# A change to a kernel

A Trainium2 kernel in Tile. Each change is traced through the code before it is run; then its result is given, and at the end why.

## The inputs

From the reference program:

~~~python
D_MODEL = 1024
BATCH = 1
SEQ = 256
DEPTH = 2
GRID_W = 64
CTX_LEN = 256
HEAD_DIM = 64
NA_HEADS = 6
NA_WIN_R = 8
NA_WIN_C = 16
RET_HEADS = 6
RET_CHUNK = 128
POOL_WINDOWS = (2, 4, 8, 16)
POOL_GROUP = 64
NA_WIDTH = NA_HEADS * HEAD_DIM
RET_WIDTH = RET_HEADS * HEAD_DIM
POOL_WIDTH = POOL_GROUP * len(POOL_WINDOWS)
D_MIX = NA_WIDTH + RET_WIDTH + POOL_WIDTH
O_NA_Q = 0
O_NA_K = O_NA_Q + NA_WIDTH
O_NA_V = O_NA_K + NA_WIDTH
O_RET_Q = O_NA_V + NA_WIDTH
O_RET_K = O_RET_Q + RET_WIDTH
O_RET_V = O_RET_K + RET_WIDTH
O_RET_G = O_RET_V + RET_WIDTH
O_POOL = O_RET_G + RET_WIDTH
D_PROJ = O_POOL + POOL_WIDTH
ROPE_BASE = 10000.0
ROPE_PAIRS = HEAD_DIM // 4
PEER_HEADS = 8
PEER_NKEYS = 128
PEER_KEY_DIM = 128
PEER_TOPK = 16
PEER_BLOCK = 128
N_EXPERTS = PEER_NKEYS * PEER_NKEYS
NORM_EPS = 1e-6
NEG_INF = -1e30
kernel_name = 'hybrid_na_retention_pool_peer_dit'
_drawn_inputs = setup_inputs
def setup_inputs(seed: int = 0) -> dict:
    key = jax.random.key(seed)
    ks = jax.random.split(key, 21)
    f32 = jnp.float32
    def nrm(k, shape, scale):
        return jax.random.normal(k, shape, f32) * scale
    base_logit = jnp.log(2.0 ** (5.0 + jnp.arange(RET_HEADS, dtype=f32)) - 1.0)
    return {
        'x': nrm(ks[0], (BATCH, SEQ, D_MODEL), 1.0),
        'c': nrm(ks[1], (BATCH, D_MODEL), 1.0),
        'ctx': nrm(ks[2], (BATCH, CTX_LEN, D_MODEL), 1.0),
        'c_ctx': nrm(ks[3], (D_MODEL,), 1.0),
        'norm1_w': 1.0 + nrm(ks[4], (DEPTH, D_MODEL), 0.02),
        'norm2_w': 1.0 + nrm(ks[5], (DEPTH, D_MODEL), 0.02),
        'w_ada': nrm(ks[6], (DEPTH, D_MODEL, 6 * D_MODEL), 0.5 * D_MODEL ** -0.5),
        'b_ada': nrm(ks[7], (DEPTH, 6 * D_MODEL), 0.01),
        'w_in': nrm(ks[8], (DEPTH, D_MODEL, D_PROJ), D_MODEL ** -0.5),
        'w_out': nrm(ks[9], (DEPTH, D_MIX, D_MODEL), D_MIX ** -0.5),
        'na_rpb': nrm(ks[10], (DEPTH, NA_HEADS, 2 * NA_WIN_R - 1, 2 * NA_WIN_C - 1), 0.02),
        'ret_decay_fwd': base_logit + nrm(ks[11], (DEPTH, RET_HEADS), 0.01),
        'ret_decay_bwd': base_logit + nrm(ks[12], (DEPTH, RET_HEADS), 0.01),
        'ret_gn_w': 1.0 + nrm(ks[13], (DEPTH, RET_WIDTH), 0.02),
        'pool_w': nrm(ks[14], (DEPTH, len(POOL_WINDOWS), POOL_GROUP, POOL_GROUP), POOL_GROUP ** -0.5),
        'pool_scale': 1.0 + nrm(ks[15], (DEPTH, POOL_WIDTH), 0.02),
        'peer_wq': nrm(ks[16], (DEPTH, D_MODEL, PEER_HEADS * 2 * PEER_KEY_DIM), D_MODEL ** -0.5),
        'peer_keys': nrm(ks[17], (DEPTH, 2, PEER_HEADS, PEER_NKEYS, PEER_KEY_DIM), PEER_KEY_DIM ** -0.5),
        'peer_u': nrm(ks[18], (DEPTH, N_EXPERTS, D_MODEL), D_MODEL ** -0.5),
        'peer_v': nrm(ks[19], (DEPTH, N_EXPERTS, D_MODEL), 0.5),
        'final_norm_w': 1.0 + nrm(ks[20], (D_MODEL,), 0.02),
    }
def setup_inputs(seed=0):
    import zlib
    import numpy as np
    out = dict(_drawn_inputs(seed))
    spreads = {}
    factors = {'norm1_w': 4.308,
     'norm2_w': 23.266,
     'b_ada': 2.804,
     'na_rpb': 64.0,
     'ret_gn_w': 7.173,
     'pool_scale': 6.969,
     'final_norm_w': 8.335}
    for name, (base, spread) in spreads.items():
        noise = np.random.default_rng([zlib.crc32(name.encode()), seed]).standard_normal(out[name].shape)
        drawn = base * np.exp(spread * noise) if base else spread * noise
        out[name] = jnp.asarray(drawn.astype(out[name].dtype))
    for name, factor in factors.items():
        out[name] = (out[name] * factor).astype(out[name].dtype)
    return out
~~~

## The kernel

This version passes the check below. Parts that the changes do not touch are left out, as marked.

~~~python
# ... lines 1 to 3 stand in the diff
import concourse.tile as tile
from concourse import mybir
from concourse.masks import make_identity
from concourse._compat import with_exitstack
F32 = mybir.dt.float32
F32R = mybir.dt.float32r
BF = mybir.dt.bfloat16
I32 = mybir.dt.int32
U32 = mybir.dt.uint32
AF = mybir.ActivationFunctionType
OP = mybir.AluOpType
AX = mybir.AxisListType
PS = bass.MemoryType.PSUM
DR = bass.MemoryType.DRAM
P = 128
D = 1024
KD = D // P
T = 256
NB = T // P
DEPTH = 2
NH = 6
HD = 64
W6 = NH * HD
# ... lines 27 to 31 left out
QSCALE = HD ** -0.5
class Stream:
    pass
@with_exitstack
def trunk(ctx, tc, A, dbg=None):
    nc = tc.nc
    V, S, G, PE = nc.vector, nc.scalar, nc.gpsimd, nc.tensor
    cst = ctx.enter_context(tc.tile_pool(name="cst", bufs=1))
    per = ctx.enter_context(tc.tile_pool(name="per", bufs=1))
# ... lines 41 to 46 stand in the diff
            for n, (bufs, sp) in kw.items():
                if sp is None:
                    setattr(Q, n, st.enter_context(tc.tile_pool(name=n, bufs=bufs)))
                else:
# ... lines 51 to 57 stand in the diff
        return Q.wk.tile([P, D], F32, name="big", bufs=2)
    def ps_tile():
        return Q.pa.tile([P, 512], F32, name="a")
    def pj_tile():
        return Q.pj.tile([P, 512], F32, name="j")
    ident = cst.tile([P, P], F32, name="ident")
    make_identity(nc, ident)
    ones = cst.tile([P, 1], F32, name="ones")
    G.memset(ones, 1.0)
    iota16 = cst.tile([P, 16], F32, name="iota16")
    nc.sync.dma_start(iota16, A["iota16"])
    rope = cst.tile([P, NB, 64], F32, name="rope")
    nc.sync.dma_start(rope, A["rope"])
    dtab = cst.tile([P, 384], F32, name="dtab")
    nc.sync.dma_start(dtab, A["dtab"])
    etab = cst.tile([P, 4, NB], F32, name="etab")
    nc.sync.dma_start(etab, A["etab"])
    nbias = [cst.tile([P, 512], F32, name=f"nbias{i}") for i in range(2)]
    for t in nbias:
        G.memset(t[:, 256:], 0.0)
    nbi = [0]
    w2T = cst.tile([P, DEPTH, KD], F32, name="w2T")
    nc.sync.dma_start(w2T, A["norm2_wT"])
    iota128 = cst.tile([P, P], F32, name="iota128")
    nc.sync.dma_start(iota128, A["iota128"])
    w1T = cst.tile([P, DEPTH, KD], F32, name="w1T")
    nc.sync.dma_start(w1T, A["norm1_wT"])
    lgx = cst.tile([P, DEPTH, 12], F32, name="lgx")
    nc.sync.dma_start(lgx, A["decay"])
    psc = cst.tile([P, DEPTH, 2], F32, name="psc")
# ... lines 88 to 97 left out
        V.tensor_scalar(ti, v.bitcast(I32), 1, None, op0=OP.logical_shift_right)
        V.tensor_scalar(r.bitcast(I32), ti, -1, 0x5F3759DF, op0=OP.mult, op1=OP.add)
        for _ in range(iters):
# ... lines 101 to 110 left out
    S.activation(ce, ccl, AF.Exp, scale=-1.0)
    V.tensor_scalar(ce, ce, 1.0, None, op0=OP.add)
# ... lines 113 to 117 left out
    V.tensor_scalar(la, lgx, -1.0, None, op0=OP.mult)
    V.tensor_tensor(out=la, in0=la, in1=lgx, op=OP.min)
    S.activation(la, la, AF.Exp)
    V.tensor_scalar(lb, la, 2.0, None, op0=OP.add)
# ... lines 122 to 124 left out
    V.tensor_scalar(lg, lb, 1.0 / 19, 1.0 / 17, op0=OP.mult, op1=OP.add)
# ... lines 126 to 129 left out
    V.tensor_scalar(lb, lgx, 0.0, None, op0=OP.min)
    V.scalar_tensor_tensor(lg, lg, -2.0, lb, op0=OP.mult, op1=OP.add)
    nlg = cst.tile([P, DEPTH, 12], F32, name="nlg")
    V.tensor_scalar(nlg, lg, -1.0, None, op0=OP.mult)
    class Lay:
        pass
    def lay(l):
        L = Lay()
        L.l = l
        L.md = [dr.tile([P, 512], F32, name=f"mods{l}{g}") for g in range(3)]
# ... lines 140 to 146 stand in the diff
                c0 = g * 2048 + h * 1024
                nc.sync.dma_start(w.rearrange("p a b -> p (a b)"), A["w_ada"][L.l, k * P:(k + 1) * P, c0:c0 + 1024])
# ... lines 149 to 154 stand in the diff
        V.tensor_add(m, ps, bt)
        nc.sync.dma_start(L.md[g], m)
        pt = ps_tile()
        for q in range(4):
            PE.transpose(pt[:, q * P:(q + 1) * P], m[:, q * P:(q + 1) * P], ident)
        mv = L.modT[g].rearrange("p r (j q) -> p q j r", j=4)
        for q in range(4):
            V.tensor_copy(mv[:, q], pt[:, q * P:(q + 1) * P].rearrange("p (j z) -> p j z", z=32)[:, :, 0:2])
    def modv(L, vec, r):
        return L.modT[vec // 2][:, r, 8 * (vec % 2):8 * (vec % 2) + 8]
    def bcast_vec(L, vec, r, h, t=None):
        j = (vec % 2) * 2 + h
        t = t2k() if t is None else t
        nc.sync.dma_start(t, L.md[vec // 2][32 * j + r:32 * j + r + 1, :].partition_broadcast(P))
        return t
    def bcast_row(ap):
        t = t2k()
        nc.sync.dma_start(t, ap.partition_broadcast(P))
        return t
    def rms(blocks):
        n = len(blocks)
        ss = sm.tile([P, n], F32, name="ss", tag=f"ss{n}")
        for i, b in enumerate(blocks):
            jk = big()
            S.activation(jk, X[b], AF.Square, accum_out=ss[:, i:i + 1])
        V.tensor_scalar(ss, ss, 1.0 / D, EPS, op0=OP.mult, op1=OP.add)
        return rsqrt(ss, n)
    def put_pair(pair, idx, src):
        hi, lo = pair[0][idx], pair[1][idx]
        S.activation(hi, src, AF.Copy)
        V.tensor_sub(lo, src, hi)
    def norm_T(blocks, pair, mod, L, wT, sc_vec, sh_vec):
# ... lines 187 to 193 left out
        for b0 in blocks[::2]:
            rs = rms([b0, b0 + 1])
            for b in (b0, b0 + 1):
# ... lines 197 to 199 left out
                for q in range(2):
# ... lines 201 to 205 left out
                    for i in range(4):
                        k = q * 4 + i
                        if i % 2:
                            S.activation(t[:, i * P:(i + 1) * P], ps[:, i * P:(i + 1) * P], AF.Identity,
                                         scale=a_ap[:, k:k + 1], bias=b_ap[:, k:k + 1])
# ... lines 211 to 215 left out
    def dec_head(l, h):
        t = Q.fe.tile([P, 384], F32, name="dect", bufs=1)
# ... lines 218 to 221 left out
        S.activation(t, t, AF.Exp)
        V.scalar_tensor_tensor(u, dtab, 0.0, t, op0=OP.is_equal, op1=OP.mult)
        V.tensor_add(t, t, u)
        return t
    def exp_table(l):
        ex = per.tile([P, 2, NB, 12], F32, name="exps")
        for z in range(2):
            for b in range(NB):
                for d_ in range(2):
                    V.tensor_scalar(ex[:, z, b, 6 * d_:6 * d_ + 6], lg[:, l, 6 * d_:6 * d_ + 6],
                                    etab[:, 2 * z + d_, b:b + 1], None, op0=OP.mult)
        S.activation(ex, ex, AF.Exp)
        return ex
    wn = [0]
    def wload(src_ap, n):
        for q in range(4):
            w = Q.wp.tile([P, 2, 512], F32, name="wr", bufs=3)
            nc.sync.dma_start(w[:, :, :n], src_ap[q * 256:(q + 1) * 256, :].rearrange("(k p) c -> p k c", p=P))
            hi = Q.wp.tile([P, 2, 512], F32R, name="whi", bufs=2)
            lo = Q.wp.tile([P, 2, 512], F32R, name="wlo", bufs=2)
            S.activation(hi[:, :, :n], w[:, :, :n], AF.Copy)
            wn[0] += 1
            (G if wn[0] % 4 == 0 else V).tensor_tensor(out=lo[:, :, :n], in0=w[:, :, :n], in1=hi[:, :, :n], op=OP.subtract)
            for k in range(2):
                yield 2 * q + k, hi[:, k, :n], lo[:, k, :n]
    def copy_T(src_list):
        ps = ps_tile()
        n = len(src_list)
# ... lines 250 to 265 stand in the diff
        pss = {b: pj_tile() for b in blocks}
        for k, wh, wl in wload(src_ap, n):
            for b in blocks:
                c = slice(b * P, (b + 1) * P)
                PE.matmul(pss[b][:, :n], hh[:, k, c], wh, start=(k == 0), stop=False)
                PE.matmul(pss[b][:, :n], hh[:, k, c], wl, start=False, stop=False)
                PE.matmul(pss[b][:, :n], hl[:, k, c], wh, start=False, stop=(k == KD - 1))
            if k % 2:
                pump(pm)
        return pss
    def proj_T(src_ap, n, pair, t0, N, pm=0):
        hh, hl = pair
        m = n // P
        pss = [pj_tile() for _ in range(m)]
        for k, wh, wl in wload(src_ap, n):
            for i in range(m):
                c = slice(i * P, (i + 1) * P)
                PE.matmul(pss[i][:, :N], wh[:, c], hh[:, k, t0:t0 + N], start=(k == 0), stop=False)
                PE.matmul(pss[i][:, :N], wh[:, c], hl[:, k, t0:t0 + N], start=False, stop=False)
                PE.matmul(pss[i][:, :N], wl[:, c], hh[:, k, t0:t0 + N], start=False, stop=(k == KD - 1))
            if k % 2:
                pump(pm)
        return pss
    def rope_apply(o, ps, b):
        tmp = Q.fe.tile([P, W6], F32, name="ge", bufs=2)
        S.activation(tmp, ps, AF.Copy)
        pv = tmp.rearrange("p (h f u z) -> p h f u z", f=2, u=2, z=16)
        ov = o.rearrange("p (h f u z) -> p h f u z", f=2, u=2, z=16)
        for f in range(2):
            cb = rope[:, b, 16 * f:16 * f + 16].unsqueeze(1).to_broadcast([P, NH, 16])
            sb = rope[:, b, 32 + 16 * f:48 + 16 * f].unsqueeze(1).to_broadcast([P, NH, 16])
            x1, x2 = pv[:, :, f, 0], pv[:, :, f, 1]
            t = t1k()[:, :].rearrange("p (a h z) -> p a h z", a=2, z=16) if False else \
                Q.fe.tile([P, 4, NH, 16], F32, name="rt", bufs=1)
            V.tensor_mul(t[:, 0], x1, cb)
            G.tensor_tensor(out=t[:, 1], in0=x2, in1=sb, op=OP.mult)
            V.tensor_mul(t[:, 2], x1, sb)
            G.tensor_tensor(out=t[:, 3], in0=x2, in1=cb, op=OP.mult)
            V.tensor_sub(ov[:, :, f, 0], t[:, 0], t[:, 1])
            V.tensor_add(ov[:, :, f, 1], t[:, 2], t[:, 3])
    ALL, XB = [0, 1, 2, 3], [2, 3]
    def attention(l, F, b):
        r = 1 if b < 2 else 0
# ... lines 309 to 315 stand in the diff
            q = F.qT[p0:p0 + 64, pr, b * P:(b + 1) * P]
            mx = sm.tile([P, 1], F32, name="mx")
            pt_ = t2k()
            kx = (b // 2) * T
            PE.matmul(ps[:, 0:256], q, F.kT[p0:p0 + 64, pr, kx:kx + T], start=True, stop=True)
            if not r:
                nb_t = nbias[nbi[0] % 2]
                nbi[0] += 1
                nc.sync.dma_start(nb_t[:, :256], A["na_bias"][l, h, (b % 2) * P:(b % 2) * P + P, :])
                PE.matmul(ps[:, 256:512], q, F.kT[p0:p0 + 64, pr, 0:T], start=True, stop=True)
                sc_ = t2k()
                V.tensor_tensor_reduce(out=sc_, in0=ps, in1=nb_t, scale=1.0, scalar=-3.0e38,
                                       op0=OP.add, op1=OP.max, accum_out=mx)
                V.tensor_scalar(mx, mx, -1.0, None, op0=OP.mult)
                S.activation(pt_, sc_, AF.Exp, bias=mx, accum_out=rsum[:, h:h + 1])
            else:
# ... lines 332 to 338 stand in the diff
                          F.vna[:, kb[i], h * HD:(h + 1) * HD], start=(i == 0), stop=(i == nk - 1))
            yield
        V.reciprocal(rsum, rsum)
# ... lines 342 to 349 stand in the diff
        t0 = b0 * P
        y = Q.fe.tile([P, NB, NH, HD], F32, name="rety", bufs=1)
        if r == 0:
            for b in range(NB):
                for pr in range(3):
                    pc = ps_tile()
                    PE.matmul(pc[:, :256], F.rT[:, pr, t0 + b * P:t0 + (b + 1) * P], F.R[:, pr].rearrange("p h e -> p (h e)"),
                              start=True, stop=True)
                    cr = Q.fe.tile([P, 2, 2, HD], F32, name="t1k", bufs=4)
                    for d_ in range(2):
                        V.tensor_mul(cr[:, d_],
                                     pc[:, :256].rearrange("p (h d e) -> p h d e", h=2, d=2)[:, :, d_],
# ... lines 362 to 370 stand in the diff
            ps = ps_tile()
# ... lines 372 to 392 stand in the diff
        V.tensor_reduce(out=mu, in_=yf, op=OP.add, axis=AX.X)
        V.tensor_scalar(mu, mu, 1.0 / HD, None, op0=OP.mult)
        V.tensor_sub(yf, yf, mu.unsqueeze(2).to_broadcast([P, NB * NH, HD]))
        sq = big()
        sqv = sq[:, :NB * W6].rearrange("p (a d) -> p a d", d=HD)
        S.activation(sqv, yf, AF.Square)
        V.tensor_reduce(out=var, in_=sqv, op=OP.add, axis=AX.X)
        V.tensor_scalar(var, var, 1.0 / HD, EPS, op0=OP.mult, op1=OP.add)
        rs = rsqrt(var, NB * NH)
        V.tensor_mul(yf, yf, rs.unsqueeze(2).to_broadcast([P, NB * NH, HD]))
# ... lines 403 to 410 stand in the diff
        pwt = Q.fe.tile([P, 2, P], F32, name="t1k", bufs=4)
        nc.sync.dma_start(pwt, A["pool_bd"][l])
        for pr in range(2):
            mt = big().rearrange("p (b g t) -> p b g t", b=NB, g=2)
            nc.sync.dma_start(mt, A["pool_mt"][:, :, 2 * pr:2 * pr + 2, :])
            ps = ps_tile()
            for b in range(NB):
                PE.matmul(ps, pls[b][:, pr * P:(pr + 1) * P], mt[:, b].rearrange("p a t -> p (a t)"),
                          start=(b == 0), stop=(b == NB - 1))
            dT = t1k()
            for hh in range(2):
# ... lines 422 to 430 stand in the diff
        qb = XB if last else ALL
        q0, qn = (T, T) if last else (0, 2 * T)
        F = Stream()
# ... lines 434 to 440 stand in the diff
        F.rT = Q.fe.tile([P, 6, 512], F32, name="rT")
        F.rv = Q.fe.tile([P, 4, W6], F32, name="rv")
        F.sg = Q.fe.tile([P, 4, W6], F32, name="sg")
        F.R = Q.fe.tile([P, 3, 2, P], F32, name="Rst")
        G.memset(F.R, 0.0)
        pss = proj_T(wi[:, 384:768], 384, hT, 0, 512)
        for i in range(3):
            S.activation(F.kT[:, i, :], pss[i], AF.Copy)
        pss = proj(wi[:, 768:1152], 384, hT, ALL)
        for b in ALL:
            S.activation(F.vna[:, b], pss[b][:, :W6], AF.Copy)
# ... lines 452 to 459 stand in the diff
        rks = []
        pss = proj(wi[:, 1536:1920], 384, hT, ALL, 1)
        for b in ALL:
            o = Q.wk.tile([P, W6], F32, name="rq", bufs=3)
            if b >= 2:
                rope_apply(o, pss[b][:, :W6], b - 2)
            else:
                S.activation(o, pss[b][:, :W6], AF.Copy)
            if b < 2:
                rks.append(o)
            if b in qb:
                S.activation(F.rT[:, 3:6, b * P:(b + 1) * P], copy_T([o[:, i * P:(i + 1) * P] for i in range(3)]),
                             AF.Copy, scale=QSCALE)
            if b == 1:
                for pr in range(3):
                    ps = ps_tile()
                    for c in range(NB):
                        vw = Q.fe.tile([P, 2, 2, HD], F32, name="t1k", bufs=4)
                        for hh in range(2):
                            h = 2 * pr + hh
                            for d_ in range(2):
                                V.tensor_scalar(vw[:, hh, d_], F.rv[:, c, h * HD:(h + 1) * HD],
                                                L.ex[:, 1, c, 6 * d_ + h:6 * d_ + h + 1], None, op0=OP.mult)
                        PE.matmul(ps[:, :256], rks[c][:, pr * P:(pr + 1) * P], vw.rearrange("p a b c -> p (a b c)"),
                                  start=(c == 0), stop=(c == NB - 1))
                    for hh in range(2):
                        S.activation(F.R[hh * 64:(hh + 1) * 64, pr, hh, :],
                                     ps[hh * 64:(hh + 1) * 64, hh * P:(hh + 1) * P], AF.Copy, scale=QSCALE)
        pss = proj(wi[:, 1152:1536], 384, hT, qb, 1)
        for b in qb:
            o = Q.wk.tile([P, W6], F32, name="rq", bufs=3)
            if b >= 2:
                rope_apply(o, pss[b][:, :W6], b - 2)
            else:
                S.activation(o, pss[b][:, :W6], AF.Copy)
            V.tensor_copy(F.rT[:, 0:3, b * P:(b + 1) * P], copy_T([o[:, i * P:(i + 1) * P] for i in range(3)]))
        pss = proj(wi[:, 2304:2688], 384, hT, qb, 1)
        gnw = Q.fe.tile([P, W6], F32, name="ge", bufs=2)
        nc.sync.dma_start(gnw, A["ret_gn_w"][l:l + 1, :].partition_broadcast(P))
        for b in qb:
            e = Q.fe.tile([P, W6], F32, name="ge", bufs=2)
            S.activation(e, pss[b][:, :W6], AF.Exp, scale=-1.0)
            V.tensor_scalar(e, e, 1.0, None, op0=OP.add)
# ... lines 503 to 532 stand in the diff
        V.max_index(out=i16[:, 0:8], in_max=v16[:, 0:8], in_values=vals)
        V.match_replace(out=w[:, :n], in_to_replace=v16[:, 0:8], in_values=vals, imm_value=-3.0e38)
        V.max(out=v16[:, 8:16], in_=w[:, :n])
        V.max_index(out=i16[:, 8:16], in_max=v16[:, 8:16], in_values=w[:, :n])
    def route(v16, i16, pk):
        va = v16.rearrange("p (h t) k -> p h t k", t=2)
        cand_ = big()
        cand = cand_[:, :PH * NC112].rearrange("p (h c) -> p h c", c=NC112)
        V.tensor_tensor(out=cand[:, :, 0:64].rearrange("p h (i j) -> p h i j", j=16),
                        in0=va[:, :, 0, 0:4].unsqueeze(3).to_broadcast([P, PH, 4, 16]),
                        in1=va[:, :, 1, :].unsqueeze(2).to_broadcast([P, PH, 4, 16]), op=OP.add)
        V.tensor_tensor(out=cand[:, :, 64:112].rearrange("p h (i j) -> p h i j", j=4),
                        in0=va[:, :, 0, 4:16].unsqueeze(3).to_broadcast([P, PH, 12, 4]),
                        in1=va[:, :, 1, 0:4].unsqueeze(2).to_broadcast([P, PH, 12, 4]), op=OP.add)
        c16 = Q.fe.tile([P, PH, TK], F32, name="c16", bufs=1)
        ci = Q.fe.tile([P, PH, TK], U32, name="ci", bufs=1)
        for h in range(PH):
            top16(cand[:, h, :], c16[:, h, :], ci[:, h, :], NC112)
        e = Q.fe.tile([P, PH, TK], F32, name="gexp", bufs=1)
        V.tensor_tensor(out=e, in0=c16, in1=c16[:, :, 0:1].to_broadcast([P, PH, TK]), op=OP.subtract)
        S.activation(e, e, AF.Exp)
        gs = sm.tile([P, PH], F32, name="gs")
        V.tensor_reduce(out=gs, in_=e, op=OP.add, axis=AX.X)
        V.reciprocal(gs, gs)
        gate = Q.fe.tile([P, PH, TK], F32, name="gate", bufs=1)
        V.tensor_tensor(out=gate, in0=e, in1=gs.unsqueeze(2).to_broadcast([P, PH, TK]), op=OP.mult)
        ii = [Q.fe.tile([P, PH, TK], I32, name=f"ii{z}", bufs=1) for z in range(4)]
        ci_ = ci.bitcast(I32)
        V.tensor_scalar(ii[0], ci_, 4, None, op0=OP.logical_shift_right)
        V.tensor_scalar(ii[1], ci_, 2, None, op0=OP.logical_shift_right)
        V.tensor_scalar(ii[2], ci_, 3, None, op0=OP.bitwise_and)
        V.tensor_scalar(ii[3], ci_, 12, None, op0=OP.bitwise_and)
        sel_i = Q.fe.tile([P, PH, TK], F32, name="sel_i", bufs=1)
        sel_j = Q.fe.tile([P, PH, TK], F32, name="sel_j", bufs=1)
        V.scalar_tensor_tensor(sel_i, ii[1], -12.0, ii[0], op0=OP.add, op1=OP.max)
        V.scalar_tensor_tensor(sel_j, ci_, 64.0, ii[3], op0=OP.is_lt, op1=OP.mult)
        V.tensor_tensor(out=sel_j, in0=sel_j, in1=ii[2], op=OP.add)
        ib16 = Q.fe.tile([P, 16, 16], BF, name="ib16", bufs=1)
        V.tensor_copy(ib16, i16)
        iv = ib16.rearrange("p (h t) k -> p h t k", t=2)
        idf = []
        for z, sl in ((0, sel_i), (1, sel_j)):
            eq_ = big()
            eq = eq_.bitcast(BF).rearrange("p (h k z) -> p h k z", k=TK, z=16)
            V.tensor_tensor(out=eq, in0=sl.unsqueeze(3).to_broadcast([P, PH, TK, 16]),
                            in1=iota16.unsqueeze(1).unsqueeze(1).to_broadcast([P, PH, TK, 16]), op=OP.is_equal)
            V.tensor_tensor(out=eq, in0=eq, in1=iv[:, :, z, :].unsqueeze(2).to_broadcast([P, PH, TK, 16]), op=OP.mult)
            o = Q.fe.tile([P, PH, TK], F32, name=f"id{z}", bufs=1)
            V.tensor_reduce(out=o, in_=eq, op=OP.add, axis=AX.X)
            idf.append(o)
        flat = lambda t: t.rearrange("p h k -> p (h k)")
        flat = lambda t: t.rearrange("p h k -> p (h k)")
# ... lines 585 to 597 stand in the diff
            nc.sync.dma_start(kT[:, :n], A["keysT"][l, :, s0:s0 + n, :])
            pss = proj_T(A["peer_wq"][l, :, s0 * P:(s0 + n) * P], n * P, h2, t0, N)
            qT = Q.fe.tile([P, 3, 512], F32, name="qrT", bufs=2)
            for i in range(n):
                S.activation(qT[:, i, t0:t0 + N], pss[i][:, :N], AF.Copy)
            for b in blocks:
                ps = ps_tile()
# ... lines 605 to 611 stand in the diff
        return v16, i16
# ... lines 613 to 633 stand in the diff
        LA = 5
        def __init__(self, l, L, h2, gd, blocks):
            self.l, self.L, self.h2, self.gd, self.blocks = l, L, h2, gd, blocks
            self.t0, self.N = blocks[0] * P, len(blocks) * P
            self.ge, self.av = {}, {}
        def first(self, a):
            hh, hl = self.h2
            t = slice(self.t0, self.t0 + self.N)
            ur = Q.du.tile([P, KD, P], F32, name="ur", bufs=2)
            nc.sync.dma_start(ur, A["uT"][self.l, a])
            uh = Q.du.tile([P, KD, P], F32R, name="uh", bufs=2)
            ul = Q.du.tile([P, KD, P], F32R, name="ul", bufs=2)
            S.activation(uh, ur, AF.Copy)
            (G if a % 4 == 3 else V).tensor_tensor(out=ul, in0=ur, in1=uh, op=OP.subtract)
            ps = Q.pS.tile([P, 512], F32, name="s", bufs=2)[:, :self.N]
            for k in range(KD):
                PE.matmul(ps, uh[:, k], hh[:, k, t], start=(k == 0), stop=False)
                PE.matmul(ps, uh[:, k], hl[:, k, t], start=False, stop=False)
                PE.matmul(ps, ul[:, k], hh[:, k, t], start=False, stop=(k == KD - 1))
            ge = Q.du.tile([P, 512], F32, name="ge", bufs=self.LA)[:, :self.N]
            S.activation(ge, ps, AF.Gelu)
            self.ge[a] = ge
        def mid(self, a):
            SB, N = self.SB, self.N
            nch = N // 32
            if a % SB == 0:
                gs = Q.dv.tile([P, 16, SB, 32], F32, name="gs", bufs=2)
                c0 = self.t0 // 32
# ... lines 662 to 677 left out
        def last(self, n, j):
# ... lines 679 to 693 left out
        def run(self, done):
            SB, NA_ = self.SB, P
            nb = len(self.blocks)
            self.y = [Q.dv.tile([P, D], F32, name=f"y{j}") for j in range(nb)]
            for n in range(NA_ // SB):
                for a in range(n * SB, (n + 1) * SB):
                    nxt = a + 1
                    while done < min(nxt + 1, NA_):
                        self.first(done)
                        done += 1
                    self.mid(a)
                for j in range(nb):
                    self.last(n, j)
                for a in range(n * SB, (n + 1) * SB):
                    self.av.pop(a)
            for j, b in enumerate(self.blocks):
                for h in range(2):
                    gb = Q.dv.tile([P, 512], F32, name="gb", bufs=2)
                    bcast_vec(self.L, 5, 1 if b < 2 else 0, h, gb)
                    c = slice(h * 512, (h + 1) * 512)
                    V.tensor_mul(gb, self.y[j][:, c], gb)
                    V.tensor_add(X[b][:, c], X[b][:, c], gb)
    Ls = [lay(l) for l in range(DEPTH)]
    for l in range(DEPTH):
        last = l == DEPTH - 1
        L = Ls[l]
# ... lines 720 to 746 stand in the diff
        rs = rms(XB)
        fw = [bcast_row(A["final_norm_w"][:, hf * 512:(hf + 1) * 512]) for hf in range(2)]
        for b in XB:
            o = big()
            for hf in range(2):
                c = slice(hf * 512, (hf + 1) * 512)
                V.scalar_tensor_tensor(o[:, c], X[b][:, c], rs[:, b - 2:b - 1], fw[hf], op0=OP.mult, op1=OP.mult)
            nc.sync.dma_start(A["out"][(b - 2) * P:(b - 1) * P, :], o)
def layout(inputs):
    f = np.float32
    I = {k: np.asarray(v) for k, v in inputs.items()}
# ... lines 758 to 761 left out
    o["cc"] = cc.reshape(KD, P, 2).transpose(1, 0, 2)
# ... lines 763 to 768 left out
    o["norm1_wT"] = I["norm1_w"].reshape(DEPTH, KD, P).transpose(2, 0, 1)
    o["norm2_wT"] = I["norm2_w"].reshape(DEPTH, KD, P).transpose(2, 0, 1)
    o["iota128"] = np.broadcast_to(np.arange(P, dtype=f)[None], (P, P))
    o["final_norm_w"] = I["final_norm_w"].reshape(1, D)
    o["w_in"] = I["w_in"]
    o["w_out"] = I["w_out"]
# ... lines 775 to 811 left out
def build(nc, arrays, dbg=None):
    A = {k: nc.dram_tensor(f"in_{k}_dram", a.shape, mybir.dt.from_np(a.dtype), kind="ExternalInput").ap()
         for k, a in arrays.items()}
    A["out"] = nc.dram_tensor("out_0_dram", (T, D), F32, kind="ExternalOutput").ap()
# ... lines 816 to 825 left out
~~~

## The check

Each version is built for the chip and then run in the instruction-level simulator with its race detector on. The run must end, and the outputs must be finite and agree with the reference within bounds. A version can fail by a data race, a semaphore race, a deadlock, NaN or inf, wrong values, a read of memory that it has not written, or a refusal by the build. The simulator fills memory that was never written with NaN and refuses most reads of bytes that still belong to an earlier tile. Tile gives a tile its slot at its first write; tiles of one tag take their slots in the order in which the code first writes them, while other ready work may be reordered; a deadlock over slots is found when the kernel is built. The race detector takes semaphore waits and drains, with what follows from them, as order. Queue order serves between TensorE's matmuls and transposes, except in the row-tile case below; on another engine it does not order a compute instruction's write after an earlier compute instruction's read, whatever the distance. It also counts as data races, when nothing orders them, two engines on one PSUM bank and 32-partition quadrant, reads included; two matmuls from different row tiles of one tiling mode into one bank and quadrant; and two Pool instructions in which different Q7 cores both read or both write the same 16 partitions, the cores being counted from each operand's start partition. A wait on an engine's compute instruction covers its earlier compute instructions. Most reads of SBUF or PSUM bytes last written under another tensor's name are refused, padding included.

## Change 1, to the kernel above

~~~diff
--- before.py
+++ after.py
@@ -1,3 +1,4 @@
+from itertools import chain
 from contextlib import ExitStack, contextmanager
 import numpy as np
 import concourse.bass as bass
@@ -41,6 +42,7 @@
     sm = ctx.enter_context(tc.tile_pool(name="sm", bufs=4))
     dr = ctx.enter_context(tc.tile_pool(name="dr", bufs=1, space=DR))
     Q = Stream()
+    TB = 10
     @contextmanager
     def pools(**kw):
         with ExitStack() as st:
@@ -51,7 +53,7 @@
                     setattr(Q, n, st.enter_context(tc.tile_pool(name=n, bufs=bufs, space=sp)))
             yield
     def t2k():
-        return Q.wk.tile([P, 512], F32, name="t2k", bufs=5)
+        return Q.wk.tile([P, 512], F32, name="t2k", bufs=TB)
     def t1k():
         return Q.fe.tile([P, 256], F32, name="t1k", bufs=4)
     def big():
@@ -140,7 +142,10 @@
         L.modT = [per.tile([P, 2, 16], F32, name=f"modT{g}", bufs=2) for g in range(3)]
         return L
     def ada(L, g):
-        ps = ps_tile()
+        for _ in ada_g(L, g):
+            pass
+    def ada_g(L, g):
+        ps = pj_tile()
         for k in range(KD):
             for h in range(2):
                 w = Q.wp.tile([P, 2, 512], F32, name="wr", bufs=3)
@@ -149,6 +154,7 @@
                 for j in (2 * h, 2 * h + 1):
                     PE.matmul(ps[32 * j:32 * j + 32, :], cact[:, k, :], w[:, j % 2],
                               start=(k == 0), stop=(k == KD - 1), tile_position=(0, 32 * j))
+            yield
         bt = t2k()
         nc.sync.dma_start(bt, A["b_adaL"][L.l, :, g, :])
         m = t2k()
@@ -250,16 +256,20 @@
         for i, a in enumerate(src_list):
             PE.transpose(ps[:, i * P:(i + 1) * P], a, ident)
         return ps[:, :n * P].rearrange("p (a t) -> p a t", t=P)
-    bg = []
+    lanes = []
+    def lane(*gens):
+        lanes.append(chain(*gens))
     def pump(n=1):
-        while bg and n:
+        while lanes and n:
+            g = lanes.pop(0)
             try:
-                next(bg[0])
+                next(g)
+                lanes.append(g)
                 n -= 1
             except StopIteration:
-                bg.pop(0)
+                pass
     def drain():
-        while bg:
+        while lanes:
             pump(1)
     def proj(src_ap, n, pair, blocks, pm=0):
         hh, hl = pair
@@ -309,7 +319,7 @@
         nk = 2 if r else 4
         kb = [b // 2 * 2, b // 2 * 2 + 1, 0, 1]
         rsum = sm.tile([P, NH], F32, name="rsum")
-        po = ps_tile()
+        po = Q.pq.tile([P, 512], F32, name="po")
         for h in range(NH):
             pr, p0 = h // 2, 64 * (h % 2)
             ps = ps_tile()
@@ -332,7 +342,7 @@
                 V.tensor_reduce(out=mx, in_=ps[:, 0:256], op=OP.max, axis=AX.X)
                 V.tensor_scalar(mx, mx, -1.0, None, op0=OP.mult)
                 S.activation(pt_[:, :256], ps[:, :256], AF.Exp, bias=mx, accum_out=rsum[:, h:h + 1])
-            pT = Q.wk.tile([P, 4, P], F32, name="t2k", bufs=5)
+            pT = Q.wk.tile([P, 4, P], F32, name="t2k", bufs=TB)
             S.activation(pT[:, :nk], copy_T([pt_[:, i * P:(i + 1) * P] for i in range(nk)]), AF.Copy)
             for i in range(nk):
                 PE.matmul(po[:, h * HD:(h + 1) * HD], pT[:, i, :],
@@ -342,8 +352,7 @@
         on = Q.fe.tile([P, W6], F32, name="ge", bufs=2)
         V.tensor_mul(on.rearrange("p (h d) -> p h d", d=HD), po[:, :W6].rearrange("p (h d) -> p h d", d=HD),
                      rsum.unsqueeze(2).to_broadcast([P, NH, HD]))
-        put_pair(F.catT, (slice(None), slice(0, 3), slice(b * P, (b + 1) * P)),
-                 copy_T([on[:, i * P:(i + 1) * P] for i in range(3)]))
+        S.activation(F.catT[:, 0:3, b * P:(b + 1) * P], copy_T([on[:, i * P:(i + 1) * P] for i in range(3)]), AF.Copy)
         yield
     def retention(l, F, L, r):
         b0 = 0 if r else 2
@@ -362,9 +371,6 @@
                                      L.ex[:, 0, b, 6 * d_ + 2 * pr:6 * d_ + 2 * pr + 2].unsqueeze(2).to_broadcast([P, 2, HD]))
                     G.tensor_tensor(out=y[:, b, 2 * pr:2 * pr + 2], in0=cr[:, 0], in1=cr[:, 1], op=OP.add)
                 yield
-        pin = ps_tile()
-        pin2 = ps_tile()
-        pin = [pin, pin2]
         for h in range(NH):
             pr, p0 = h // 2, 64 * (h % 2)
             dect = dec_head(l, h)
@@ -372,21 +378,20 @@
             for m in range(NB):
                 PE.matmul(ps[:, m * 256:(m + 1) * 256], F.rT[p0:p0 + 64, 3 + pr, t0 + m * P:t0 + (m + 1) * P],
                           F.rT[p0:p0 + 64, pr, t0:t0 + T], start=True, stop=True)
-            sd = Q.wk.tile([P, NB, T], F32, name="t2k", bufs=5)
+            sd = Q.wk.tile([P, NB, T], F32, name="t2k", bufs=TB)
             for m in range(NB):
                 off = 128 if m == 0 else 0
                 V.tensor_mul(sd[:, m], ps[:, m * 256:(m + 1) * 256], dect[:, off:off + 256])
+            pin = ps_tile()[:, :2 * HD].rearrange("p (b d) -> p b d", b=NB)
             for b in range(NB):
                 for m in range(NB):
-                    PE.matmul(pin[b][:, h * HD:(h + 1) * HD], sd[:, m, b * P:(b + 1) * P],
+                    PE.matmul(pin[:, b], sd[:, m, b * P:(b + 1) * P],
                               F.rv[:, b0 + m, h * HD:(h + 1) * HD], start=(m == 0), stop=(m == NB - 1))
+            if r == 0:
+                V.tensor_add(y[:, :, h], pin, y[:, :, h])
+            else:
+                S.activation(y[:, :, h], pin, AF.Copy)
             yield
-        for b in range(NB):
-            pv = pin[b][:, :W6].rearrange("p (h d) -> p h d", d=HD)
-            if r == 0:
-                V.tensor_add(y[:, b], pv, y[:, b])
-            else:
-                V.tensor_copy(y[:, b], pv)
         yf = y.rearrange("p b h d -> p (b h) d")
         mu = sm.tile([P, NB * NH], F32, name="mu")
         var = sm.tile([P, NB * NH], F32, name="var")
@@ -403,8 +408,8 @@
         y2 = y.rearrange("p b h d -> p b (h d)")
         for b in range(NB):
             V.tensor_mul(y2[:, b], y2[:, b], F.sg[:, b0 + b])
-            put_pair(F.catT, (slice(None), slice(3, 6), slice((b0 + b) * P, (b0 + b + 1) * P)),
-                     copy_T([y2[:, b, i * P:(i + 1) * P] for i in range(3)]))
+            S.activation(F.catT[:, 3:6, (b0 + b) * P:(b0 + b + 1) * P],
+                         copy_T([y2[:, b, i * P:(i + 1) * P] for i in range(3)]), AF.Copy)
         yield
     def pooling(l, F, r, pls):
         t0 = 0 if r else T
@@ -422,9 +427,7 @@
                 S.activation(dT[hh * 64:hh * 64 + 64, :], ps[hh * 64:hh * 64 + 64, hh * T:(hh + 1) * T], AF.Copy)
             p2 = ps_tile()
             PE.matmul(p2[:, :T], pwt[:, pr, :], dT, start=True, stop=True)
-            t = t1k()
-            V.tensor_scalar(t, p2[:, :T], psc[:, l, pr:pr + 1], None, op0=OP.mult)
-            put_pair(F.catT, (slice(None), 6 + pr, slice(t0, t0 + T)), t)
+            V.tensor_scalar(F.catT[:, 6 + pr, t0:t0 + T], p2[:, :T], psc[:, l, pr:pr + 1], None, op0=OP.mult)
             yield
     def frontend(l, L, hT):
         last = l == DEPTH - 1
@@ -434,7 +437,7 @@
         wi = A["w_in"][l]
         L.ex = exp_table(l)
         norm_T(ALL, hT, None, L, w1T[:, l], 1, 0)
-        F.catT = (Q.fe.tile([P, KD, 512], F32R, name="cat_hi"), Q.fe.tile([P, KD, 512], F32R, name="cat_lo"))
+        F.catT = Q.fe.tile([P, KD, 512], F32, name="cat")
         F.kT = Q.fe.tile([P, 3, 512], F32, name="kT")
         F.qT = Q.fe.tile([P, 3, 512], F32, name="qT")
         F.vna = Q.fe.tile([P, 4, W6], F32, name="vna")
@@ -452,8 +455,7 @@
         pss = proj_T(wi[:, 0:384], 384, hT, q0, qn)
         for i in range(3):
             S.activation(F.qT[:, i, q0:q0 + qn], pss[i][:, :qn], AF.Copy, scale=QSCALE)
-        for b in qb:
-            bg.append(attention(l, F, b))
+        lane(*[attention(l, F, b) for b in qb])
         pss = proj(wi[:, 1920:2304], 384, hT, ALL, 1)
         for b in ALL:
             S.activation(F.rv[:, b], pss[b][:, :W6], AF.Copy)
@@ -503,30 +505,28 @@
             V.reciprocal(e, e)
             V.tensor_mul(e, e, pss[b][:, :W6])
             G.tensor_tensor(out=F.sg[:, b], in0=e, in1=gnw, op=OP.mult)
-        rets = [retention(l, F, L, r) for r in ((0,) if last else (1, 0))]
-        for g_ in rets:
-            bg.insert(0, g_)
-            break
-        bg.extend(rets[1:])
+        lane(*[retention(l, F, L, r) for r in ((0,) if last else (1, 0))])
         pss = proj(wi[:, 2688:2944], 256, hT, qb, 2)
         pls = {}
         for b in qb:
             o = Q.fe.tile([P, 4 * HD], F32, name="pl", bufs=4)
             S.activation(o, pss[b][:, :256], AF.Copy)
             pls[b] = o
-        for r in ((0,) if last else (1, 0)):
-            bg.append(pooling(l, F, r, [pls[0 if r else 2], pls[1 if r else 3]]))
+        lane(*[pooling(l, F, r, [pls[0 if r else 2], pls[1 if r else 3]]) for r in ((0,) if last else (1, 0))])
         if l == 0:
-            ada(L, 1)
+            lane(ada_g(L, 1), ada_g(L, 2))
         drain()
+        for k in (6, 7, 3, 4, 5, 0, 1, 2):
+            put_pair(hT, (slice(None), k, slice(q0, q0 + qn)), F.catT[:, k, q0:q0 + qn])
         for hf in range(2):
             gb = {r: bcast_vec(L, 2, r, hf) for r in ((0,) if last else (1, 0))}
-            pss = proj(A["w_out"][l, :, hf * 512:(hf + 1) * 512], 512, F.catT, qb)
+            pss = proj(A["w_out"][l, :, hf * 512:(hf + 1) * 512], 512, hT, qb)
             for b in qb:
                 tm = t2k()
                 V.tensor_mul(tm, pss[b], gb[1 if b < 2 else 0])
                 xs = X[b][:, hf * 512:(hf + 1) * 512]
                 V.tensor_add(xs, xs, tm)
+        drain()
     def top16(vals, v16, i16, n):
         w = sm.tile([P, P], F32, name="mrep")
         V.max(out=v16[:, 0:8], in_=vals)
@@ -585,13 +585,13 @@
         ps = ps_tile()
         for z, t in enumerate((idf[0], idf[1], gate)):
             PE.transpose(ps[:, z * P:(z + 1) * P], flat(t), ident)
-        S.activation(pk[:, 0], ps[:, 0:P], AF.Copy, scale=-1.0)
-        V.tensor_copy(pk[:, 3], ps[:, 0:P])
-        V.tensor_copy(pk[:, 1:3], ps[:, P:384].rearrange("p (a t) -> p a t", t=P))
+        V.tensor_copy(pk[:, 0:3], ps[:, :384].rearrange("p (a t) -> p a t", t=P))
+        S.activation(pk[:, 3], ps[:, P:2 * P], AF.Copy, scale=-1.0)
+        S.activation(pk[:, 4], ps[:, 0:P], AF.Copy, scale=-1.0)
     def route_scores(l, h2, blocks):
         t0, N = blocks[0] * P, len(blocks) * P
-        v16 = {b: Q.fe.tile([P, 16, 16], F32, name=f"v16_{b}") for b in blocks}
-        i16 = {b: Q.fe.tile([P, 16, 16], U32, name=f"i16_{b}") for b in blocks}
+        v16 = {b: Q.fv.tile([P, 16, 16], F32, name=f"v16_{b}") for b in blocks}
+        i16 = {b: Q.fv.tile([P, 16, 16], U32, name=f"i16_{b}") for b in blocks}
         for s0 in (0, 3, 6, 9, 12, 15):
             n = min(3, 16 - s0)
             kT = Q.wk.tile([P, 3, P], F32, name="rq", bufs=3)
@@ -605,7 +605,7 @@
                 for i in range(n):
                     PE.matmul(ps[:, i * P:(i + 1) * P], qT[:, i, b * P:(b + 1) * P], kT[:, i, :],
                               start=True, stop=True)
-                scs = Q.wk.tile([P, 4, P], F32, name="t2k", bufs=5)
+                scs = Q.wk.tile([P, 4, P], F32, name="t2k", bufs=TB)
                 S.activation(scs[:, :n], ps[:, :n * P].rearrange("p (a t) -> p a t", t=P), AF.Copy)
                 for i in range(n):
                     top16(scs[:, i, :], v16[b][:, s0 + i, :], i16[b][:, s0 + i, :], P)
@@ -613,21 +613,28 @@
     def gate_block(gd, b, pk):
         for tcn in range(4):
             st = Q.fe.tile([P, P, 32], F32, name="gst")
-            for q in range(8):
-                ps = ps_tile()
-                for i in range(4):
-                    c = tcn * 32 + q * 4 + i
-                    oa = Q.fe.tile([P, P], F32, name="oa", bufs=4)
-                    ob = Q.fe.tile([P, P], F32, name="ob", bufs=4)
-                    if c % 10 in (1, 5, 8):
-                        S.activation(oa, iota128, AF.Abs, bias=pk[:, 0, c:c + 1])
-                        S.activation(oa, oa, AF.Relu, scale=-1.0, bias=ones)
-                    else:
-                        (V if c % 10 in (0, 3, 6) else G).tensor_scalar(oa, iota128, pk[:, 3, c:c + 1], None, op0=OP.is_equal)
-                    V.tensor_scalar(ob, iota128, pk[:, 1, c:c + 1], pk[:, 2, c:c + 1], op0=OP.is_equal, op1=OP.mult)
-                    PE.matmul(ps[:, i * P:(i + 1) * P], ob, oa, start=True, stop=True)
-                S.activation(st[:, :, 4 * q:4 * q + 4].rearrange("p a t -> p t a"),
-                             ps.rearrange("p (t a) -> p t a", a=P), AF.Copy)
+            for q8 in range(4):
+                c0 = tcn * 32 + q8 * 8
+                for q in range(2):
+                    ps = ps_tile()
+                    for i in range(4):
+                        c = c0 + q * 4 + i
+                        ob = Q.fe.tile([P, P], F32, name="ob", bufs=8)
+                        oa = Q.fe.tile([P, P], F32, name="oa", bufs=8)
+                        if c % 8 in (0, 3):
+                            S.activation(oa, iota128, AF.Abs, bias=pk[:, 4, c:c + 1])
+                            S.activation(oa, oa, AF.Relu, scale=-1.0, bias=ones)
+                        else:
+                            G.tensor_scalar(oa, iota128, pk[:, 0, c:c + 1], None, op0=OP.is_equal)
+                        if c % 8 in (2, 6):
+                            S.activation(ob, iota128, AF.Abs, bias=pk[:, 3, c:c + 1])
+                            S.activation(ob, ob, AF.Relu, scale=-2.0, bias=pk[:, 2, c:c + 1])
+                        else:
+                            V.tensor_scalar(ob, iota128, pk[:, 1, c:c + 1], pk[:, 2, c:c + 1], op0=OP.is_equal, op1=OP.mult)
+                        PE.matmul(ps[:, i * P:(i + 1) * P], ob, oa, start=True, stop=True)
+                    t0 = q8 * 8 + q * 4
+                    S.activation(st[:, :, t0:t0 + 4].rearrange("p a t -> p t a"),
+                                 ps.rearrange("p (t a) -> p t a", a=P), AF.Copy)
             nc.sync.dma_start(gd[b * 4 + tcn], st)
     class Dense:
         SB = 4
@@ -720,27 +727,29 @@
         qb = XB if last else ALL
         with pools(hp=(1, None)):
             hT = (Q.hp.tile([P, KD, 512], F32R, name="h_hi"), Q.hp.tile([P, KD, 512], F32R, name="h_lo"))
-            with pools(wp=(2, None), wk=(2, None), fe=(1, None), pj=(4, PS), pa=(4, PS)):
+            with pools(wp=(2, None), wk=(2, None), fe=(1, None), pj=(4, PS), pa=(3, PS), pq=(1, PS)):
                 if l == 0:
                     ada(L, 0)
                 frontend(l, L, hT)
-                if l == 0:
-                    ada(L, 2)
                 norm_T(qb, hT, None, L, w2T[:, l], 4, 3)
             gd = dr.tile([16, P, P, 32], F32, name=f"gd{l}")
             dn = Dense(l, L, hT, gd, qb)
             with pools(du=(1, None), pS=(1, PS)):
-                with pools(fe=(1, None), wk=(2, None), wp=(2, None), pj=(3, PS), pa=(3, PS)):
-                    v16, i16 = route_scores(l, hT, qb)
-                    for a in range(dn.LA - 1):
-                        dn.first(a)
-                    for b in qb:
-                        pk = Q.fe.tile([P, 4, P], F32, name="pk", bufs=2)
-                        route(v16[b], i16[b], pk)
-                        gate_block(gd, b, pk)
-                    if not last:
-                        for g in range(3):
-                            ada(Ls[l + 1], g)
+                with pools(fv=(1, None)):
+                    with pools(fe=(1, None), wk=(2, None), wp=(2, None), pj=(3, PS), pa=(3, PS)):
+                        v16, i16 = route_scores(l, hT, qb)
+                        for a in range(2):
+                            dn.first(a)
+                        if not last:
+                            for g in range(3):
+                                ada(Ls[l + 1], g)
+                    with pools(fe=(1, None), wk=(2, None), pa=(6, PS)):
+                        for b in qb:
+                            pk = Q.fe.tile([P, 5, P], F32, name="pk", bufs=2)
+                            route(v16[b], i16[b], pk)
+                            gate_block(gd, b, pk)
+                        for a in range(2, dn.LA - 1):
+                            dn.first(a)
                 with pools(dv=(1, None), po=(1, PS)):
                     dn.run(dn.LA - 1)
     with pools(wk=(2, None)):
~~~

### Trace

1. Hunks in diff order.
   - `chain` import; `TB = 10`; tag `t2k` goes from 5 to 10 slots of 2 KiB at every use.
   - `ada` becomes generator `ada_g`; its accumulator moves from tag `a` (pool pa) to tag `j` (pool pj), with a yield per k.
   - `bg` becomes round-robin `lanes`.
   - Attention: `po` moves to pool `pq`, one bank; the output goes to a F32 `catT`.
   - Retention: two banks held through six heads become one `pin` tile per head; `y[:, :, h]` is written per head.
   - Pooling writes `catT` directly.
   - Frontend: `catT` is one F32 tile; lanes are registered; after `drain()`, `put_pair(hT, ...)` refills hT and the w_out projection reads hT.
   - `route`: pk gets five rows in a new order.
   - `route_scores`: v16/i16 come from pool `fv`.
   - `gate_block`: reworked loops, `oa`/`ob` 8 slots, ScalarE one-hots for both operands.
   - Main loop: pa=3 plus pq=1; the routing phase is split into two pool scopes; `ada(L, 2)` moves; `dn.first` calls are split 2 + 2.

2. PSUM banks. Frontend: pj 4 + pa 3 + pq 1 = 8. Scores scope: pS tag `s` 2 + pj 3 + pa 3 = 8. Gate scope: 2 + 6 = 8. All fit 8 banks.

3. SBUF in the frontend. `t2k` grows 5 x 2048 = 10240 bytes. `cat_hi` and `cat_lo` were 16384 bytes each, and `cat` is one 16384. Net change is minus 6144 bytes. The scores scope gains 10 KiB of `t2k` but no longer holds `gst` (128 x 32 x 4 = 16 KiB), `oa`, `ob` or the route tiles. v16/i16 only move (8 x 1 KiB). The gate scope drops wp (`wr` 3 + `whi` 2 + `wlo` 2, 4 KiB each, 28 KiB) and adds 4 KiB for `oa`/`ob` and 1 KiB for pk. Each of these three scopes is smaller than its predecessor; the final wk one is not, but it holds little.

4. Does `ada_g` contend for pj with projections? `lane(ada_g(L, 1), ada_g(L, 2))` is registered after the last proj of the frontend proper, whose four tiles are copied into `pl` in the loop before it. So it runs only in `drain()`, where no lane other than this one uses pj. It holds one of four slots across 8 yields. Each `wr` tile is read inside its own step. w_out's proj comes after the drain. Its readers: `bcast_vec(L, 2, ...)` uses md[1], norm_T vectors 4 and 3 use modT[2] and modT[1], and Dense.run's `bcast_vec(self.L, 5, ...)` uses md[2]; both generators have ended by then. Layer 1's three come from `ada(Ls[l + 1], g)` in the scores scope, where pj, pa, wp and wk all exist.

5. The four column tiles of `ada_g` write one bank, at partitions 32j. By the Trainium skill's PSUM page, `first_mm` clears the bank only on the quadrants written, so `start=(k == 0)` of j=1 leaves j=0 alone. The row range is the same for all four, so the row-tile collision does not arise. Moving the tile to another pool changes neither fact.

6. Lanes. `pump` pops the head, steps it, appends it; a finished one is dropped without counting. `drain` loops until the list is empty. Attention needs qT, kT and vna, all written before its lane. Retention needs rT, R, rv and sg, all written before its lane. Pooling needs `pls`, filled before.

7. Can interleaving starve a slot? Tiles held across yields: `po` and `rsum` in attention, `rety` in retention, `pwt` (tag `t1k`) in pooling, the pj tile in ada. `po` has one slot, and only one attention generator is alive at a time because they are chained; block b's last read is `V.tensor_mul(on..., po...)` before block b+1 writes. `rety` is likewise chained.

8. `pwt` is the interesting one. In layer 0 retention makes 4 steps during the pumped proj (2 pumps x 4, shared by two lanes). The drain then takes its steps 5, 6, 7, 8 beside pooling's four. Step 8 is r=0, b=0, writing three `cr` tiles of tag `t1k` near pooling's r=0 `pwt` and its `dT`s. Possible order: pwt, dT, cr, cr, cr, dT. If slots rotated strictly, the third `cr` would wait for `pwt`, whose last reader needs the later dT. Is rotation strict? Slots come from a free pool, and the printed passing code confirms it: `gnw` holds one of two `ge` slots while four `e` tiles pass, with `gnw` read by the last one. Under strict rotation the second `e` would already block. So with `pwt` holding one slot, the other three serve `cr` and `dT`, each freed by work already written. No cycle.

9. pa with 3 slots: an attention step uses `ps` then copy_T's tile; a retention step `ps` then `pin`; pooling `ps` then `p2`. None survives a yield, so at most two are needed by any step, and earlier tiles need nothing later.

10. `t2k`: attention's `pt_`, `sc_`, `pT` and retention's `sd` die inside their step; ada's `bt` and `m` are in its last one. `dect` has one slot and is read before the yield. `ge` as `on` lives in one step, and `gnw` is allocated after its proj's pumps.

11. Retention's `pin` is [P, 2, 64] in one bank. Group b=0 runs m=0 with start, m=1 with stop, then b=1 starts. The start clears bits, not data, so the finished `pin[:, 0]` stays. Shapes: `y[:, :, h]` is [P, 2, 64], matching. For r=0, GpSimd wrote all six heads of both blocks of `y` before the head loop, then V adds; one operand is PSUM, which is allowed. For r=1, ScalarE writes every h before the mean reduce. Each byte of `y` is written first.

12. `catT` coverage: attention k 0..2 for b in qb, retention 3..5 for two blocks per r, pooling 6+pr over T columns. For the last layer only columns 256..511 are written, and `put_pair` reads `slice(q0, q0 + qn)` = 256..511. All eight k are in the tuple. Are hT's earlier readers finished? All projections precede in program order and lanes never read hT, so Tile's write-after-read tracking covers it. hT is rewritten by norm_T afterwards. Hi is still rounded to F32R, lo is source minus hi, as before, so w_out sees the same pair.

13. pk rows: `pk[:, 0:3]` = id0, id1, gate; row 3 = -id1 (from P:2P); row 4 = -id0. In gate_block, `oa` compares with row 0 or takes |iota - id0| with row 4, then Relu(1 - |.|). `ob` compares with row 1 times row 2, or takes |iota - id1| through row 3, then Relu(-2|.| + gate). Equal index gives gate. At distance 1 the argument is gate - 2, and gate is a softmax weight at most 1, so it is negative and gives 0. Exact.

14. Loop indices: tcn=0, q8=0, q=0: c 0..3, t0=0. Middle tcn=1, q8=2, q=1: c = 32+16+4 = 52..55, t0=20, matching c-32. Last tcn=3, q8=3, q=1: c=124..127, t0=28. All 32 columns of `st` are written before the DMA. GpSimd touches only SBUF, always from partition 0, so its cores keep their own partitions.

15. Gate scope pools: route uses big (wk), fe, pa and sm; `dn.first` uses du and pS, which are open outside. No wp or pj use. v16 and i16 live in fv, still open. `first` is called for 0,1 then 2,3, giving four, equal to `dn.run(dn.LA - 1)`; tag `ge` has 5 slots, so no wait.

16. Weighing. The omitted lines of norm_T and Dense are unaffected. No fault was found. The riskiest new access is the interleaved `t1k` use around `pwt`, closed by the free-pool allocation that `gnw` with its four `e` tiles already relies on. Next is the overwrite of hT, closed by tracked dependencies and full coverage. The forecast is that this version passes.

Verdict before the run: it passes the check (chance of passing: 88 in 100).

### Result

The version passed the check.

## Why change 1 passed

A near version deadlocked:

~~~text
DeadlockException: Deadlock detected!
Tile exps_17008 (needed by I-17009, InstTensorScalarPtr from kernel.py::236) is waiting for a slot of tag 'exps' (without tag= or offset=, a tile's tag is its name) of pool 'per' (bufs=1); all of that tag's slots are held by exps_258.
Tile a_1702 (needed by I-1703, InstMatmult from kernel.py::377) is waiting for a slot of tag 'a' (without tag= or offset=, a tile's tag is its name) of pool 'pa' (bufs=3); all of that tag's slots are held by a_1598, a_1674, a_1675.
[cut]
~~~

From that version to this one (the hunks that bear on the fault; 4 others are left out):

~~~diff
--- before.py
+++ after.py
@@ -256,14 +257,18 @@
             PE.transpose(ps[:, i * P:(i + 1) * P], a, ident)
         return ps[:, :n * P].rearrange("p (a t) -> p a t", t=P)
-    bg = []
+    lanes = []
+    def lane(*gens):
+        lanes.append(chain(*gens))
     def pump(n=1):
-        while bg and n:
+        while lanes and n:
+            g = lanes.pop(0)
             try:
-                next(bg[0])
+                next(g)
+                lanes.append(g)
                 n -= 1
             except StopIteration:
-                bg.pop(0)
+                pass
     def drain():
-        while bg:
+        while lanes:
             pump(1)
     def proj(src_ap, n, pair, blocks, pm=0):
@@ -315,5 +320,5 @@
         kb = [b // 2 * 2, b // 2 * 2 + 1, 0, 1]
         rsum = sm.tile([P, NH], F32, name="rsum")
-        po = ps_tile()
+        po = Q.pq.tile([P, 512], F32, name="po")
         for h in range(NH):
             pr, p0 = h // 2, 64 * (h % 2)
@@ -367,7 +372,4 @@
                     G.tensor_tensor(out=y[:, b, 2 * pr:2 * pr + 2], in0=cr[:, 0], in1=cr[:, 1], op=OP.add)
                 yield
-        pin = ps_tile()
-        pin2 = ps_tile()
-        pin = [pin, pin2]
         for h in range(NH):
             pr, p0 = h // 2, 64 * (h % 2)
@@ -381,15 +383,14 @@
                 off = 128 if m == 0 else 0
                 V.tensor_mul(sd[:, m], ps[:, m * 256:(m + 1) * 256], dect[:, off:off + 256])
+            pin = ps_tile()[:, :2 * HD].rearrange("p (b d) -> p b d", b=NB)
             for b in range(NB):
                 for m in range(NB):
-                    PE.matmul(pin[b][:, h * HD:(h + 1) * HD], sd[:, m, b * P:(b + 1) * P],
+                    PE.matmul(pin[:, b], sd[:, m, b * P:(b + 1) * P],
                               F.rv[:, b0 + m, h * HD:(h + 1) * HD], start=(m == 0), stop=(m == NB - 1))
+            if r == 0:
+                V.tensor_add(y[:, :, h], pin, y[:, :, h])
+            else:
+                S.activation(y[:, :, h], pin, AF.Copy)
             yield
-        for b in range(NB):
-            pv = pin[b][:, :W6].rearrange("p (h d) -> p h d", d=HD)
-            if r == 0:
-                V.tensor_add(y[:, b], pv, y[:, b])
-            else:
-                V.tensor_copy(y[:, b], pv)
         yf = y.rearrange("p b h d -> p (b h) d")
         mu = sm.tile([P, NB * NH], F32, name="mu")
@@ -455,8 +456,5 @@
         for i in range(3):
             S.activation(F.qT[:, i, q0:q0 + qn], pss[i][:, :qn], AF.Copy, scale=QSCALE)
-        if l == 0:
-            bg.append(ada_g(L, 1))
-        for b in qb:
-            bg.append(attention(l, F, b))
+        lane(*[attention(l, F, b) for b in qb])
         pss = proj(wi[:, 1920:2304], 384, hT, ALL, 1)
         for b in ALL:
@@ -508,9 +506,5 @@
             V.tensor_mul(e, e, pss[b][:, :W6])
             G.tensor_tensor(out=F.sg[:, b], in0=e, in1=gnw, op=OP.mult)
-        rets = [retention(l, F, L, r) for r in ((0,) if last else (1, 0))]
-        for g_ in rets:
-            bg.insert(0, g_)
-            break
-        bg.extend(rets[1:])
+        lane(*[retention(l, F, L, r) for r in ((0,) if last else (1, 0))])
         pss = proj(wi[:, 2688:2944], 256, hT, qb, 2)
         pls = {}
@@ -735,5 +728,5 @@
         with pools(hp=(1, None)):
             hT = (Q.hp.tile([P, KD, 512], F32R, name="h_hi"), Q.hp.tile([P, KD, 512], F32R, name="h_lo"))
-            with pools(wp=(2, None), wk=(2, None), fe=(1, None), pj=(4, PS), pa=(3, PS), pd=(1, PS)):
+            with pools(wp=(2, None), wk=(2, None), fe=(1, None), pj=(4, PS), pa=(3, PS), pq=(1, PS)):
                 if l == 0:
                     ada(L, 0)
~~~

The easiest place to break was tag `a` of pool `pa`, cut to 3 slots while generators keep PSUM tiles across a `yield`. The deciding rule, from the code and the message, is that tiles held across a yield, where their last reads need later tiles of the same tag, plus those one step needs at once must fit the tag's slots.

In the near version `po = ps_tile()` belonged to a half-done attention block. In layer 0, 16 pump steps precede the retention: 8 go to `ada_g(L, 1)`, 7 to attention block 0 and 1 to block 1. `bg.insert(0, g_)` then put retention in front, and it took `pin` and `pin2` for six heads. The score tile `ps` was a fourth. The message shows `a_1702` waiting while `a_1598`, `a_1674`, `a_1675` hold all three slots. They are likely `po`, `pin` and `pin2`; the message gives no variable names. The `exps` line likely follows from the same block. The kernel before the change had `pa=(4, PS)`, exactly enough.

Here `po = Q.pq.tile([P, 512], F32, name="po")` has its own bank, and `lane(*[attention(l, F, b) for b in qb])` chains the blocks, so one `po` lives at a time. The per-head `pin = ps_tile()[:, :2 * HD]...` is read before the yield. No `a` tile survives a yield, and a step needs at most two of three.

On a chip. No chip run of this version is shown, and a pass in the simulator leaves that open.

The trace in hindsight. The forecast was right. Step 9 decided it: "None survives a yield, so at most two are needed by any step", with step 7 for `po`, which has one slot and one live attention generator. Recounted, both hold. Step 16 ranked `t1k` around `pwt` as riskiest, while the near run broke on tag `a`. Step 8's 4 retention steps during the last pumped projection recount correctly: 4 pumps of 2, shared by two lanes. The pass settles its doubt about slot rotation, for the build. Step 16's remark that norm_T and Dense are unaffected rested partly on left-out lines.

To carry over. When a PSUM pool loses a slot and generators are interleaved or put in front of one another, count the tiles each suspended generator holds at its `yield` plus the most that any one step needs, and compare the sum with the tag's slots.
